# A change to a kernel

A Trainium2 kernel in Tile. Each change is traced through the code before it is run; then its result is given, and at the end why.

## The inputs

From the reference program:

~~~python
D_MODEL = 1024
BATCH = 1
SEQ = 256
DEPTH = 2
GRID_W = 64
CTX_LEN = 256
CHUNK = 64
CONV_K = 7
EPS = 1e-6
F32 = jnp.float32
M_HEADS = 16
M_HEAD_DIM = 64
M_INNER = M_HEADS * M_HEAD_DIM
M_GROUPS = 2
M_STATE = 128
M_CONV_DIM = M_INNER + 2 * M_GROUPS * M_STATE
M_IN = M_INNER + M_CONV_DIM + 2 * M_HEADS
R_HEADS = 16
R_HEAD_DIM = 64
R_W = R_HEADS * R_HEAD_DIM
R_DECAY_LORA = 64
R_AAA_LORA = 64
R_GATE_LORA = 160
R_IN = 3 * R_W + 2 * R_DECAY_LORA + 2 * R_AAA_LORA + R_GATE_LORA
R_GN_EPS = 64e-5
G_HEADS = 8
G_HEAD_DIM = 128
G_W = G_HEADS * G_HEAD_DIM
G_IN = 4 * G_W + 4 * G_HEADS
R_OFF = M_IN
G_OFF = R_OFF + R_IN
GATE_OFF = G_OFF + G_IN
N_IN = GATE_OFF + 3 * D_MODEL
D_FF = 4 * D_MODEL
kernel_name = 'hybrid_ssd_rwkv7_gdn_prefix_dit'
_first_inputs = setup_inputs
_narrow_inputs = setup_inputs
~~~

The reference program's inputs, by name, type and shape:

~~~text
x: float32 [1, 256, 1024]
c: float32 [1, 1024]
ctx: float32 [1, 256, 1024]
c_ctx: float32 [1024]
ada_w: float32 [2, 1024, 6144]
ada_b: float32 [2, 6144]
norm1_g: float32 [2, 1024]
norm2_g: float32 [2, 1024]
final_g: float32 [1024]
w_in: float32 [2, 1024, 13280]
m_conv_w: float32 [2, 7, 1536]
m_conv_b: float32 [2, 1536]
m_a_log: float32 [2, 2, 16]
m_dt_bias: float32 [2, 2, 16]
m_d: float32 [2, 16]
m_norm_g: float32 [2, 1024]
r_mu: float32 [2, 3488]
r_w0: float32 [2, 2, 1024]
r_w2: float32 [2, 2, 64, 1024]
r_a0: float32 [2, 2, 1024]
r_a2: float32 [2, 2, 64, 1024]
r_g2: float32 [2, 160, 1024]
r_k_k: float32 [2, 1024]
r_k_a: float32 [2, 1024]
r_r_k: float32 [2, 16, 64]
r_ln_g: float32 [2, 1024]
r_ln_b: float32 [2, 1024]
g_conv_w: float32 [2, 7, 3072]
g_a_log: float32 [2, 2, 8]
g_dt_bias: float32 [2, 2, 8]
g_norm_g: float32 [2, 128]
w_bm: float32 [2, 1024, 1024]
w_br: float32 [2, 1024, 1024]
w_bg: float32 [2, 1024, 1024]
w_out: float32 [2, 1024, 1024]
w_ff1: float32 [2, 1024, 4096]
w_ff2: float32 [2, 4096, 1024]
~~~

## The kernel

This version passes the check below. Parts that the changes do not touch are left out, as marked.

~~~python
import math
from contextlib import ExitStack
import concourse.bass as bass
import concourse.tile as tile
from concourse import mybir
from concourse.masks import make_identity
F32 = mybir.dt.float32
F32R = mybir.dt.float32r
AF = mybir.ActivationFunctionType
ALU = mybir.AluOpType
AX = mybir.AxisListType
D = 1024
T = 512
NL = 2
# ... lines 15 to 17 left out
GATE_OFF = 10208
# ... lines 19 to 21 left out
def weave(*parts):
    live = [[g, n, 0] for g, n in parts]
    while live:
        p = min(live, key=lambda e: (e[2] + 0.5) / e[1])
        p[2] += 1
        try:
            next(p[0])
        except StopIteration:
            live.remove(p)
            continue
        yield
def drain(g):
    for _ in g:
        pass
class Hybrid:
    def __init__(self, tc, ins, out, dbg=None):
        self.tc, self.nc, self.ins, self.out, self.dbg = tc, tc.nc, ins, out, dbg
# ... lines 39 to 41 left out
    def pool(self, name, bufs=1, space=None):
# ... lines 43 to 46 left out
    def act(self, out, in_, func, bias=0.0, scale=1.0, **kw):
        return self.nc.scalar.activation(out, in_, func, bias=bias, scale=scale, **kw)
    def tt(self, out, a, b, op=ALU.mult, eng=None):
        return (eng or self.nc.vector).tensor_tensor(out=out, in0=a, in1=b, op=op)
    def ts(self, out, a, s1, op0=ALU.mult, s2=None, op1=None, eng=None):
        e = eng or self.nc.vector
        if op1 is None:
            return e.tensor_scalar(out=out, in0=a, scalar1=s1, scalar2=None, op0=op0)
        return e.tensor_scalar(out=out, in0=a, scalar1=s1, scalar2=s2, op0=op0, op1=op1)
    def stt(self, out, a, s, b, op0=ALU.mult, op1=ALU.mult):
        return self.nc.vector.scalar_tensor_tensor(out=out, in0=a, scalar=s, in1=b, op0=op0, op1=op1)
    def mm(self, out, lhsT, rhs, start=True, stop=True, **kw):
        return self.nc.tensor.matmul(out, lhsT, rhs, start=start, stop=stop, **kw)
    def tr(self, out, in_):
        p = in_.shape[0]
        return self.nc.tensor.transpose(out, in_, self.ident[:p, :p])
    def dma(self, out, in_):
        return self.nc.sync.dma_start(out=out, in_=in_)
    def load(self, out, in_):
        return self.nc.sync.dma_start(out=out, in_=in_)
    def gen(self, shape=None, name="gen"):
        return self.ps.tile(shape or [128, 512], F32, tag="gen", name=name)
    def ggen(self, shape, name):
        return self.sp.tile(shape, F32, tag="ggen", name=name, bufs=1)
    def mmt(self, name="mm"):
        return self.mp.tile([128, T], F32, tag="mm", name=name)
# ... lines 73 to 77 left out
        self.tt(out, in_, e, ALU.pow, eng=self.nc.gpsimd)
    def consts(self, sp):
        nc, cp = self.nc, self.cp
        self.ident = cp.tile([128, 128], F32, name="ident")
# ... lines 82 to 85 left out
        gp = nc.gpsimd
# ... lines 87 to 91 left out
        self.mmask = cp.tile([128, 64], F32, name="mmask")
# ... lines 93 to 123 left out
        rows = sp.tile([128, 128], F32, name="crows")
        I = self.ins
        for li in range(NL):
# ... lines 127 to 129 left out
        ps = self.gen([128, 128], "bps")
# ... lines 131 to 136 left out
    def wblock(self, src, n=128, eng=None):
# ... lines 138 to 140 left out
            raw = self.wp.tile([128, kk, n], F32, tag="wraw", name="wraw", bufs=self.raw_bufs)
# ... lines 142 to 145 left out
    def split(self, pool, raw, shape, tag, eng=None):
# ... lines 147 to 149 left out
        self.tt(lo, raw, hi.bitcast(F32), ALU.subtract, eng=eng)
        return hi, lo
    def gemm(self, ps, w, a, t0=0, t1=T, m=128):
        ahi, alo = a
        n = 0
        for k, (whi, wlo) in enumerate(w):
# ... lines 156 to 158 left out
    def proj(self, li, col, m=128, t0=0, eng=None):
        w = self.wblock(self.ins["w_in"][li][:, col : col + m], m, eng)
        ps = self.mmt("pj")
        self.gemm(ps[0:m, t0:], w, self.h, t0, T, m)
        return ps
    def cond(self, p):
# ... lines 165 to 167 left out
        rows = p.tile([16, 128], F32, name="crw")
# ... lines 169 to 173 left out
        self.act(t, raw, AF.Tanh, scale=0.5)
# ... lines 175 to 178 left out
    def ada(self, li, blocks, pool):
# ... lines 180 to 183 left out
        for b in blocks:
# ... lines 185 to 192 left out
            S = pool.tile([128, 128], F32, tag="adaS", name="adaS", bufs=2)
# ... lines 194 to 200 left out
    def token_rms(self, x, pool, t0, n=1.0 / D):
        nc = self.nc
        acc = self.gen(name="nacc")
        for k in range(8):
            sq = pool.tile([128, T], F32, tag="nsq", name="nsq", bufs=3)
# ... lines 206 to 224 left out
    def norm_h(self, li, which, x, pool, t0=0, perm=False, rb=None):
# ... lines 226 to 229 left out
        B = mt[:, 3 * which]
        hhi = self.hp.tile([128, 8, T], F32R, tag="hhi", name="hhi")
        hlo = self.hp.tile([128, 8, T], F32R, tag="hlo", name="hlo")
        if rb is None:
            rb = self.token_rms(x, pool, t0)
        for k in range(8):
            t = pool.tile([128, T], F32, tag="nt", name="nt", bufs=3)
            for m, a in ((1, 0), (0, 256)):
# ... lines 238 to 241 left out
                src, hi, lo = t[:, sl], hhi[:, k, sl], hlo[:, k, sl]
                if perm and m == 0:
                    src = src.rearrange("p (r c) -> p c r", r=4)
# ... lines 245 to 249 left out
    def params(self, li, pp):
        nc, I = self.nc, self.ins
        pt = self.lp.tile([128, 4, 128], F32, name="ptab")
        rows = pp.tile([128, 4, 128], F32, name="prows")
        nc.gpsimd.memset(rows, 0.0)
        self.pc = {}
# ... lines 256 to 278 left out
        ps = self.gen(name="pps")
# ... lines 280 to 295 left out
    def scalars(self, li, sp):
        nc, I = self.nc, self.ins
# ... lines 298 to 301 left out
        with nc.allow_non_contiguous_dma(reason="a few columns"):
# ... lines 303 to 311 left out
        ps = self.mmt("sps")
# ... lines 313 to 328 left out
        self.act(e, e, AF.Exp, scale=-1.0)
# ... lines 330 to 365 left out
        last = sp.tile([64, 8], F32, name="slast")
# ... lines 367 to 384 left out
        for R, tk in ((R1, self.tokA), (R2, self.tokB)):
# ... lines 386 to 393 left out
        self.csM = lp.tile([128, 8, 16], F32, name="csM")
        self.dtM = lp.tile([128, 8, 16], F32, name="dtM")
        self.wM = lp.tile([128, 8, 16], F32, name="wM")
        for R, tk in ((cs[0:64], self.csM), (dt, self.dtM), (el, self.wM)):
            pt = self.gen(name="spm")
            for c in range(8):
                dup = sp.tile([64, 2, 64], F32, tag="sdup", name="sdup", bufs=2)
# ... lines 401 to 409 left out
    def shift_mix(self, ps, ti, out, m=128, t0=0):
        nc = self.nc
        s0 = t0 // 256
        u = self.rp.tile([128, 2, 258], F32, tag="smu", name="smu")
# ... lines 414 to 416 left out
        if isinstance(out, list):
            parts = [(out[s], ps[0:m, 256 * s : 256 * s + 256], u[0:m, s, 0:256]) for s in range(s0, 2)]
        else:
            o = out[0:m, t0:].rearrange("p (s t) -> p s t", s=2 - s0)
            parts = [(o, ps[0:m, t0:].rearrange("p (s t) -> p s t", s=2 - s0), u[0:m, s0:, 0:256])]
# ... lines 422 to 427 left out
    def rwkv_lora(self, li, gp):
        nc, I = self.nc, self.ins
        f = lambda ap: ap.bitcast(F32)
        a, b = slice(0, 64), slice(64, 128)
        LS = []
        gt = lambda: gp.tile([128, T], F32, tag="gt", name="gt")
        for i in range(2):
# ... lines 435 to 439 left out
            S = gp.tile([128, 2, T], F32R, tag=f"LS{i}", name="LS")
# ... lines 441 to 446 left out
        for hp in range(8):
# ... lines 448 to 463 left out
    def rwkv_gates(self, li, gp):
        nc, I = self.nc, self.ins
        t0 = 256 if li == NL - 1 else 0
# ... lines 467 to 508 left out
        Y = pool.tile([128, 8, 32], F32, tag="invY", name="invY", bufs=2 if tag == "rO" else 1)
# ... lines 510 to 522 left out
    def rwkv_proj(self, li, hp):
        nc, I, rp = self.nc, self.ins, self.rp
        last = li == NL - 1
        R = {}
        tiles = lambda tag: [rp.tile([128, 256], F32, tag=tag, name=tag, bufs=3) for _ in range(2)]
        for nm, i in (("k", 1), ("v", 2), ("r", 0)):
# ... lines 529 to 533 left out
            if nm == "k":
                R["kkn"] = kx = tiles("kkn")
                ps = self.gen([128, 4, 2], "kss")
                for q in range(2):
                    sq = rp.tile([128, 256], F32, tag="t3", name="ksq")
# ... lines 539 to 557 left out
    def rwkv_prep(self, li, hp, q):
        nc, rp = self.nc, self.rp
        skip = q == 0 and li == NL - 1
# ... lines 561 to 567 left out
        S = {}
        cs = rp.tile([128, 2, 256], F32, tag="rcs", name="rcs")
# ... lines 570 to 581 left out
        PP = rp.tile([128, 2, 8, 33], F32, tag="PP", name="PP")
# ... lines 583 to 588 left out
        self.act(PI, PP, AF.Exp, scale=HALF_W)
        self.act(PP, PP, AF.Exp, scale=-HALF_W)
# ... lines 591 to 596 left out
        S.update(W=W, PC=PC)
        for e in range(2):
            p = slice(64 * e, 64 * e + 64)
            eng = nc.gpsimd if e else None
# ... lines 601 to 641 left out
        if not skip:
# ... lines 643 to 645 left out
            pb = self.gen([128, 256], "bon")
# ... lines 647 to 666 left out
    def rwkv_inv(self, S, q, U):
# ... lines 668 to 679 left out
        XT = rp.tile([128, 8, 32], F32, tag="XT", name="XT", bufs=2)
# ... lines 681 to 685 left out
    def rwkv_scan(self, li, hp, q, S, Unext):
        nc, rp = self.nc, self.rp
        skip = q == 0 and li == NL - 1
        U, W, KT, XT, PC = S["U"], S["W"], S["KT"], S["XT"], S["PC"]
        sl = slice(256 * q, 256 * q + 256)
        A = [self.sp.tile([128, 512], F32, tag="sc", name=f"rA{d}") for d in range(2)]
        for s in range(8):
            cc = (s, 7 - s)
            for d in range(2):
# ... lines 695 to 699 left out
                Z = rp.tile([128, 64], F32, tag="Z", name="Z", bufs=2)
# ... lines 701 to 736 left out
        gT = rp.tile([128, 256], F32, tag="gT", name="gT")
# ... lines 738 to 744 left out
        self.ts(st[:, 0], st[:, 0], 1.0 / 64)
        self.tt(y, y, st[:, 0].unsqueeze(2).to_broadcast([128, 4, 64]), ALU.subtract)
        ys = rp.tile([128, 4, 64], F32, tag="ryT", name="rys")
        self.act(ys, y, AF.Square)
        nc.vector.tensor_reduce(out=st[:, 1], in_=ys, axis=AX.X, op=ALU.add)
        self.ts(st[:, 1], st[:, 1], 1.0 / 64, ALU.mult, 64e-5, ALU.add)
        self.rsqrt(st[:, 2], st[:, 1], 4)
        self.tt(y, y, st[:, 2].unsqueeze(2).to_broadcast([128, 4, 64]))
        yield
        py = self.gen([128, 256], "ryT")
        for j in range(2):
            self.tr(py[:, 128 * j : 128 * j + 128], yf[:, 128 * j : 128 * j + 128])
        yT = rp.tile([128, 256], F32, tag="ryT", name="ryT")
        self.act(yT, py, AF.Identity, bias=self.pc["r_ln_b"][:, hp : hp + 1], scale=self.pc["r_ln_g"][:, hp : hp + 1])
        self.tt(yT, yT, S["bT"], ALU.add, eng=nc.gpsimd)
        self.tt(yT, yT, gT, eng=nc.gpsimd)
        self.dma(self.yD[li][1][128 * hp : 128 * hp + 128, sl], yT)
        yield
    def rwkv_chain(self, li):
        units = [(hp, q) for hp in range(8) for q in range(2)]
        n = len(units)
# ... lines 766 to 770 left out
        yield from self.rwkv_proj(li, 0)
        for i in range(n + 2):
            parts = []
            if 1 <= i <= n:
                hp, q = units[i - 1]
                inv = self.rwkv_inv(St[i - 1], q, Us[q])
                next(inv)
            if i >= 2:
                hp, q = units[i - 2]
                parts.append((self.rwkv_scan(li, hp, q, St[i - 2], Us[1]), self.N_RS))
            if 1 <= i <= n:
                parts.append((inv, self.N_RI))
            if i < n:
                hp, q = units[i]
                parts.append((self.rwkv_prep(li, hp, q), self.N_RA))
                if q == 1 and hp < 7:
                    parts.append((self.rwkv_proj(li, hp + 1), self.N_RP))
            yield from weave(*parts)
            if i < n:
                St[i] = self.S1
    def conv(self, ps, w, b, out, pool, t0=0):
        nc, n_act = self.nc, self.n_act
        s0 = t0 // 256
        ns = 2 - s0
        x = pool.tile([128, 2, 262], F32, tag="cin", name="cin")
        nc.gpsimd.memset(x[:, s0:, 0:3], 0.0)
        nc.gpsimd.memset(x[:, s0:, 259:262], 0.0)
        nc.scalar.copy(x[:, s0:, 3:259], ps[:, t0:].rearrange("p (s t) -> p s t", s=ns))
        xs = lambda k: x[:, s0:, k : k + 256]
        pa = None
        for i in range(n_act):
            pi = pool.tile([128, 2, 256], F32, tag="cpr", name="cpr", bufs=2)
            if i or b is None:
                self.act(pi[:, s0:], xs(6 - i), AF.Copy, scale=w(6 - i))
            else:
                self.act(pi[:, s0:], xs(6 - i), AF.Identity, bias=b, scale=w(6 - i))
            if i:
                self.tt(pa, pa, pi[:, s0:], ALU.add, eng=nc.gpsimd)
            else:
                pa = pi[:, s0:]
        acc = pa
        for k in range(0, 7 - n_act):
            self.stt(acc, xs(k), w(k), acc, ALU.mult, ALU.add)
        self.act(xs(0), acc, AF.Tanh)
        self.stt(out[:, t0:].rearrange("p (s t) -> p s t", s=ns), xs(0), 1.0, acc, ALU.add, ALU.mult)
    def zsilu(self, li, col, out, t0, pool):
        ps = self.proj(li, col, 128, t0)
        t = pool.tile([128, T], F32, tag="cpr", name="zt", bufs=2)
        self.act(t[:, t0:], ps[:, t0:], AF.Tanh, scale=0.5)
        self.stt(out[:, t0:], t[:, t0:], 1.0, ps[:, t0:], ALU.add, ALU.mult)
    def gdn_conv(self, li, ti, dst, a=0):
        ps = self.proj(li, G_OFF + 128 * ti, 128, a)
        yield
        self.conv(ps, lambda k: self.gconv_col(k, ti), None, dst, self.gp, a)
        yield
    def gdn_ss(self, x, a, tag, bufs=1):
        gp = self.gp
        ps = self.ggen([128, 4], "gss")
        sq = gp.tile([128, T], F32, tag="gsq", name="gsq")
        self.act(sq[:, a:], x[:, a:], AF.Square)
        for j in range(a // 128, 4):
            self.mm(ps[:, j : j + 1], sq[:, 128 * j : 128 * j + 128], self.ones[:, 0:1])
        se = gp.tile([128, 4], F32, tag=tag, name=tag, bufs=bufs)
        self.ts(se[:, a // 128 :], ps[:, a // 128 :], EPS, ALU.add)
        return se
    N_GA = 24
    def gdn_prep(self, li, h):
        nc, gp = self.nc, self.gp
        t0 = 256 if li == NL - 1 else 0
        j0 = t0 // 128
        KQ = gp.tile([128, 2, T], F32, tag="KQ", name="KQ", bufs=2)
# ... lines 842 to 844 left out
        bb = lambda ap, n: ap.unsqueeze(2).to_broadcast([128, ap.shape[1], n])
        E = gp.tile([128, 2, 4, 64], F32, tag="gE", name="gE", bufs=2)
        E2 = gp.tile([128, 4, 64], F32, tag="gE2", name="gE2")
        for hf in range(2):
            src = self.csG[li][hf, 16 + h : 64 : 32].rearrange("d t l -> d (t l)").unsqueeze(0).to_broadcast([64, 2, 256])
            self.load(E[64 * hf : 64 * hf + 64].rearrange("p d t l -> p d (t l)"), src)
        yield from self.gdn_conv(li, 8 + h, KQ[:, 0])
        for d in range(2):
            ct = bb(self.tokA[:, :, row(d)], 64)
            if d == 1:
                self.tt(E2, E[:, d], ct, ALU.max)
                self.tt(E2, ct, E2, ALU.subtract)
            self.tt(E[:, d], E[:, d], ct, ALU.min)
            self.tt(E[:, d], E[:, d], ct, ALU.subtract)
        self.act(E, E, AF.Exp)
        self.act(E2, E2, AF.Exp)
# ... lines 861 to 869 left out
        self.ts(ncc, cc, -1.0)
        yield
        pg = self.ggen([128, 4, 64], "ggr")
        for c in range(8):
            o = slice(64 * (c % 2), 64 * (c % 2) + 64)
            kc = KQ[:, 0, 64 * c : 64 * c + 64]
            self.mm(pg[o, c // 2], kc, kc)
        Mt = gp.tile([128, 2, 4, 64], F32, tag="gMt", name="gMt")
        for d in range(2):
            self.tt(Mt[:, d], pg, E2 if d else E[:, 0])
# ... lines 880 to 889 left out
        def rest():
            yield from self.gdn_conv(li, h, KQ[:, 1], t0)
            sq = self.gdn_ss(KQ[:, 1], t0, "gsk")
            self.rsqrt(qs[:, j0:], sq[:, j0:], 4 - j0)
            self.ts(qs[:, j0:], qs[:, j0:], 128.0**-0.5)
            for d in range(2):
                ed = E[:, d, j0:]
                self.tt(ed, ed, self.gmask[:, d].unsqueeze(1).to_broadcast([128, 4 - j0, 64]), eng=nc.gpsimd)
            yield
            pg = self.ggen([128, 4, 64], "ggr")
            for c in range(t0 // 64, 8):
                o = slice(64 * (c % 2), 64 * (c % 2) + 64)
# ... lines 902 to 915 left out
        XT = self.gXT[h % 2]
# ... lines 917 to 946 left out
    N_GB = 4
    def gdn_prep2(self, li, h):
        nc, gp = self.nc, self.gp
        t0 = 256 if li == NL - 1 else 0
        KQ, V = self.G
# ... lines 952 to 959 left out
        KE = gp.tile([128, 2, 4, 128], F32, tag="gKE", name="gKE")
# ... lines 961 to 965 left out
        self.Gs.update(nv=nv, KE=KE, KQ=KQ)
        yield
    N_GS = 8
    def gdn_scan(self, li, h, S_):
        nc, gp = self.nc, self.gp
        last = li == NL - 1
        t0 = 256 if last else 0
        nv, KE, E, KQ, XT, cc, qs = (S_[n] for n in ("nv", "KE", "E", "KQ", "XT", "cc", "qs"))
        S = gp.tile([128, 2, 128], F32, tag="gS", name="gS")
        nc.gpsimd.memset(S, 0.0)
        F = [self.sp.tile([128, 4, 128], F32, tag="gsc", name=f"gF{d}") for d in range(2)]
        osb = gp.tile([128, 4, 128], F32, tag="gos", name="gos")
        for q in range(2):
            skip = q == 0 and last
            for s in range(4):
                R = gp.tile([128, 128], F32, tag="gR", name="gR")
                VP = gp.tile([128, 128], F32, tag="gVP", name="gVP", bufs=2)
                for d in range(2):
                    c = 4 * q + (s if d == 0 else 3 - s)
                    t, hf = c // 2, c % 2
                    o, cl = slice(64 * hf, 64 * hf + 64), slice(64 * c, 64 * c + 64)
# ... lines 987 to 989 left out
                    self.mm(f[o, 0], KQ[:, 0, cl], S[:, d])
                    if not skip:
                        self.mm(f[o, 1], KQ[:, 1, cl], S[:, d])
                    nec = self.necs[o, d, t, h : h + 1]
                    self.stt(R[o], f[o, 0], nec, nv[o, t], ALU.mult, ALU.add)
                    self.mm(f[o, 0], XT[o, 4 * d + t], R[o])
                    if d == 0:
                        self.act(VP[o], f[o, 0], AF.Copy, scale=cc[o, 0, t : t + 1])
                    else:
                        nc.scalar.copy(VP[o], f[o, 0])
                    if not skip:
                        self.mm(f[o, 3], E[o, d, t], VP[o])
                    if not (q == 1 and s == 3):
                        self.mm(f[:, 2], KE[o, d, t], VP[o])
                        e0 = self.ELB[:, r_, c : c + 1]
                        self.stt(S[:, d], S[:, d], e0, f[:, 2], ALU.mult, ALU.add)
                    if not skip:
                        if s < 2:
                            self.act(osb[o, t], f[o, 1], AF.Copy, scale=ec)
# ... lines 1009 to 1013 left out
    N_GF = 4
    def gdn_finish(self, li, h):
        nc, gp = self.nc, self.gp
        t0 = 256 if li == NL - 1 else 0
        osb, qs = self.Go
        zs = gp.tile([128, T], F32, tag="gzs", name="gzs")
# ... lines 1020 to 1023 left out
        sq = gp.tile([128, 4, 128], F32, tag="gsq", name="gosq")
        self.act(sq[:, j0:], ob, AF.Square)
        st = gp.tile([128, 3, 4], F32, tag="gst", name="gst")
        a, b, c = (st[:, i, j0:] for i in range(3))
        nc.vector.tensor_reduce(out=a, in_=sq[:, j0:], axis=AX.X, op=ALU.add)
# ... lines 1029 to 1031 left out
        self.ts(a, a, EPS, ALU.add)
        self.rsqrt(c, a, n)
        self.tt(c, c, qv)
        yield
        self.tt(ob, ob, c.unsqueeze(2).to_broadcast([128, n, 128]))
        yield
        py = self.ggen([128, 4, 128], "gyT")
        for t in range(j0, 4):
            self.tr(py[:, t], osb[:, t])
        yT = gp.tile([128, T], F32, tag="gsq", name="gyT")
# ... lines 1042 to 1061 stand in the diff
        for X in self.gXT:
            self.nc.gpsimd.memset(X, 0.0)
        for h in range(9):
            scan = self.gdn_scan(li, h - 1, self.Gs) if h else None
            if h == 0:
                yield from self.gdn_prep(li, 0)
            elif h < 8:
                yield from weave((scan, self.N_GS), (self.gdn_prep(li, h), self.N_GA))
# ... lines 1070 to 1152 stand in the diff
                        self.tt(v8(o), v8(P[d]), self.tokB[:, 2 * q + c // 2, r0 : r0 + 8].unsqueeze(2).to_broadcast([128, 8, 64]))
                        offs.append((c // 2, o))
                if not (q == 1 and s == 3):
                    pst = self.sp.tile([128, 512], F32, tag="sc", name="mst")
                    self.mm(pst, Bt[64 * d : 64 * d + 64, c], xw[64 * d : 64 * d + 64, c])
                    el = self.ELB[:, 32 * d + 8 * g : 32 * d + 8 * g + 8, 4 * q + c].unsqueeze(2).to_broadcast([128, 8, 64])
# ... lines 1159 to 1192 stand in the diff
            self.ts(yt, yt, ss[:, 1:2], ALU.mult, 0.5, ALU.mult)
            yield
# ... lines 1195 to 1210 stand in the diff
            nc.scalar.copy(yhi[:, k, t0:], y[:, t0:])
            self.tt(ylo[:, k, t0:], y[:, t0:], yhi[:, k, t0:].bitcast(F32), ALU.subtract)
            if k % 4 == 3:
                yield
        for n in range(8):
            tg = bp.tile([128, T], F32, tag="tg", name="tg", bufs=2)
            c = 1024 * m + 128 * n
            self.load(tg[:, t0:], self.tD[li][c : c + 128, t0:])
            w = self.wblock(I[wn][li][:, 128 * n : 128 * n + 128], 128, eng())
            ps = self.mmt("yp")
            self.gemm(ps[:, t0:], w, (yhi, ylo), t0, T)
            dst = mixed[:, n, t0:] if first else tg[:, t0:]
            self.stt(dst, tg[:, t0:], 1.0, ps[:, t0:], ALU.add, ALU.mult)
            if not first:
                self.tt(mixed[:, n, t0:], mixed[:, n, t0:], tg[:, t0:], ALU.add)
            yield
    N_G = 10
    def residual(self, li, which, x, n, ps, t0):
        for m, a in ((1, 0), (0, 256)):
            if a >= t0:
                g = self.modT[:, li, 16 + 24 * which + n, m : m + 1]
                xs = x[:, n, a : a + 256]
                self.stt(xs, ps[:, a : a + 256], g, xs, ALU.mult, ALU.add)
# ... lines 1234 to 1241 stand in the diff
                    continue
                src, hi, lo = (z[:, k, a : a + 256] for z in (mixed, mhi, mlo))
                if li % 2 == 1 and a:
                    src = src.rearrange("p (c r) -> p r c", r=4)
                    hi, lo = (z.rearrange("p (r c) -> p r c", r=4) for z in (hi, lo))
                nc.scalar.mul(hi, src, 0.5)
                self.stt(lo, src, 0.5, hi.bitcast(F32), ALU.mult, ALU.subtract)
        yield
        for n in range(8):
            w = self.wblock(I["w_out"][li][:, 128 * n : 128 * n + 128], 128, eng())
            ps = self.mmt("op")
            self.gemm(ps[:, t0:], w, (mhi, mlo), t0, T)
            self.residual(li, 0, x, n, ps, t0)
            yield
    def mlp(self, li, x, mp, eng):
        nc, I = self.nc, self.ins
        t0 = 256 if li == NL - 1 else 0
        h = self.norm_h(li, 1, x, mp, t0)
        yield
        for g in range(4):
            fhi, flo = [], []
            for n in range(8):
                w = self.wblock(I["w_ff1"][li][:, 1024 * g + 128 * n : 1024 * g + 128 * n + 128], 128, eng())
# ... lines 1265 to 1271 left out
                nc.scalar.copy(fh[:, t0:], r[:, t0:])
                self.tt(fl[:, t0:], r[:, t0:], fh[:, t0:].bitcast(F32), ALU.subtract)
                fhi.append(fh)
                flo.append(fl)
                yield
            for n in range(8):
                w = self.wblock(I["w_ff2"][li][1024 * g : 1024 * g + 1024, 128 * n : 128 * n + 128], 128, eng())
                ps = self.mmt("f2")
                i = 0
                for k, (whi, wlo) in enumerate(w):
                    for a, b in ((whi, fhi), (whi, flo), (wlo, fhi)):
                        self.mm(ps[:, t0:], a, b[k][:, t0:], start=(i == 0), stop=(i == 23))
# ... lines 1284 to 1287 left out
    def load_x(self, pool):
# ... lines 1289 to 1291 left out
        self.dma(raw[:, 0:2], self.ins["ctx"][0].rearrange("(j p) d -> p j d", p=128))
        self.dma(raw[:, 2:4], self.ins["x"][0].rearrange("(j p) d -> p j d", p=128))
        yield
        for k in range(8):
            ps = self.gen(name="xT")
            for j in range(4):
                self.tr(ps[:, 128 * j : 128 * j + 128], raw[:, j, 128 * k : 128 * k + 128])
            nc.vector.tensor_copy(x[:, k], ps)
        self.x = x
    def final(self, x, pool):
        nc = self.nc
        rows = pool.tile([8, 128], F32, name="fgr")
        self.dma(rows, self.ins["final_g"].rearrange("(r p) -> r p", p=128))
        pg = self.gen([128, 8], "fgp")
        self.tr(pg, rows)
# ... lines 1307 to 1310 left out
        for k in range(8):
# ... lines 1312 to 1314 left out
            for j in range(2):
                self.tr(ps[:, 128 * j : 128 * j + 128], xs[:, 128 * j : 128 * j + 128])
            nc.scalar.copy(out[:, :, 128 * k : 128 * k + 128], ps[:, 0:256].rearrange("p (j c) -> p j c", j=2))
        for j in range(2):
            self.dma(self.out[0, 128 * j : 128 * j + 128], out[:, j])
    def run(self):
        nc, tc = self.nc, self.tc
        dbg = self.dbg or {}
        which = dbg.get("mix", "rgm")
        stop = dbg.get("stop")
        with ExitStack() as ctx:
            self.dp = ctx.enter_context(tc.tile_pool(name="dram", bufs=4, space=bass.MemoryType.DRAM))
            dp1 = ctx.enter_context(tc.tile_pool(name="dram1", bufs=1, space=bass.MemoryType.DRAM))
            self.cp = ctx.enter_context(self.pool("consts"))
            self.hp = ctx.enter_context(self.pool("hp"))
            dt = lambda shp, nm: [dp1.tile(shp, F32, name=f"{nm}{i}") for i in range(NL)]
# ... lines 1331 to 1336 stand in the diff
            self.condD = dp1.tile([128, 8, 32], F32, name="condD")
            self.yinit = dp1.tile([128, 8, 32], F32, name="yinitD")
            self.ps = ctx.enter_context(self.psum("ps", 2))
            lay = [ExitStack() for _ in range(NL)]
            wr = [ExitStack() for _ in range(NL)]
            def open_layer(li):
                self.lp = lay[li].enter_context(self.pool(f"lp{li}"))
                wp = wr[li].enter_context(self.pool(f"wr{li}", 3))
                return wp
            wp = open_layer(0)
            with self.pool("nx") as p, self.psum("mn", 2) as self.mp:
# ... lines 1348 to 1351 left out
                drain(lx)
                x = self.x
                rb = self.token_rms(x, p, 0)
                drain(self.ada(0, range(4), p))
# ... lines 1356 to 1358 left out
                self.dma(xD, x)
            for li in range(dbg.get("layers", NL)):
                with lay[li] as s:
                    with ExitStack() as s2:
# ... lines 1363 to 1368 left out
                        self.ig = s2.enter_context(self.pool(f"ig{li}"))
                        self.rp = s2.enter_context(self.pool(f"rp{li}"))
                        rc = self.rwkv_chain(li) if "r" in which else iter(())
                        with self.pool(f"pre{li}") as pre:
                            def first():
                                yield from self.rwkv_lora(li, pre)
                                yield from weave((self.rwkv_gates(li, pre), 8), (itake(rc, 16), 16))
# ... lines 1376 to 1382 stand in the diff
                    def eng():
                        flip[0] += 1
                        return nc.vector if li == NL - 1 and flip[0] % 3 == 0 else nc.gpsimd
                    with ExitStack() as s2:
                        self.raw_bufs, self.wk, self.n_act = 2, 8, 2
                        self.wp = s2.enter_context(self.pool(f"wm{li}", 2))
                        self.sp = s2.enter_context(self.psum(f"sq{li}", 4))
                        self.mp = s2.enter_context(self.psum(f"mq{li}", 2))
                        bp = s2.enter_context(self.pool(f"bp{li}"))
                        self.jp = s2.enter_context(self.pool(f"jp{li}"))
                        mc = self.mamba_chain(li) if "m" in which else iter(())
                        if stop == f"mix{li}":
                            drain(mc)
                            for m in range(3):
                                self.dump(f"y{li}_{m}", self.yD[li][m])
                            return
                        def two():
                            yield from self.merge(li, 1, "w_br", bp, mixed, True, eng)
                            yield from self.merge(li, 2, "w_bg", bp, mixed, False, eng)
                        drain(weave((mc, 2 * self.N_M), (two(), 2 * self.N_G)))
                    with ExitStack() as s2:
# ... lines 1404 to 1408 left out
                        self.dma(x, xD)
                        bp = s2.enter_context(self.pool(f"bo{li}"))
                        ap = s2.enter_context(self.pool(f"ad{li}"))
                        ad = self.ada(0, range(4, 12), ap) if li == 0 else iter(())
                        drain(weave((self.merge(li, 0, "w_bm", bp, mixed, False, eng), self.N_G), (ad, 8)))
                        drain(self.w_out(li, x, mixed, bp, eng))
                        self.dump(f"x1_{li}", x)
                        self.dma(xD, x)
                if li < NL - 1:
                    wp = open_layer(li + 1)
                with ExitStack() as s2:
# ... lines 1420 to 1423 left out
                    self.dma(x, xD)
# ... lines 1425 to 1427 left out
                    if li < NL - 1:
                        self.params(li + 1, ap)
                    drain(weave((self.mlp(li, x, mp, eng), self.N_F), (ad, 12)))
                    self.dump(f"x2_{li}", x)
                    if li < NL - 1:
                        self.dma(xD, x)
# ... lines 1434 to 1443 left out
_INS = ["x", "c", "ctx", "c_ctx", "ada_w", "ada_b", "norm1_g", "norm2_g", "final_g", "w_in",
        "m_conv_w", "m_conv_b", "m_a_log", "m_dt_bias", "m_d", "m_norm_g",
# ... lines 1446 to 1449 left out
def kernel(**inputs):
    import numpy as _np
    import concourse.bacc as _bacc
    from concourse.bass_utils import run_bass_kernel_spmd as _run
# ... lines 1454 to 1464 left out
~~~

## The check

Each version is built for the chip and then run in the instruction-level simulator with its race detector on. The run must end, and the outputs must be finite and agree with the reference within bounds. A version can fail by a data race, a semaphore race, a deadlock, NaN or inf, wrong values, a read of memory that it has not written, or a refusal by the build. The simulator fills memory that was never written with NaN and refuses most reads of bytes that still belong to an earlier tile. Tile gives a tile its slot at its first write; tiles of one tag take their slots in the order in which the code first writes them, while other ready work may be reordered; a deadlock over slots is found when the kernel is built.

## Change 1, to the kernel above

~~~diff
--- before.py
+++ after.py
@@ -1042,20 +1042,36 @@
         self.stt(yT[:, t0:], py.rearrange("p t v -> p (t v)")[:, t0:], self.pc["g_norm_g"][:, 0:1], zs[:, t0:], ALU.mult, ALU.mult)
         self.dma(self.yD[li][2][128 * h : 128 * h + 128, t0:], yT[:, t0:])
         yield
+    N_AH = 44
     def ahead(self, li):
         nc, gp = self.nc, self.gp
         t0 = 256 if li == NL - 1 else 0
-        for i in range(32):
-            o = gp.tile([128, T], F32, tag="gzs", name="ahead")
-            if i % 4 == 3:
-                n = i // 4
+        todo = []
+        for i in range(8):
+            todo += [("t", 3 * i + j) for j in range(3)] + [("z", i)] + [("c", 3 * i // 2 + j) for j in range(1 + i % 2)]
+        for kind, n in todo:
+            new = lambda: gp.tile([128, T], F32, tag="gzs", name="ahead")
+            rows = slice(128 * n, 128 * n + 128)
+            if kind == "z":
+                o = new()
                 self.zsilu(li, 128 * n, o, t0, gp)
-                self.dma(self.zD[li][128 * n : 128 * n + 128, t0:], o[:, t0:])
+                self.dma(self.zD[li][rows, t0:], o[:, t0:])
+            elif kind == "t":
+                ps = self.proj(li, GATE_OFF + 128 * n, 128, t0)
+                o = new()
+                self.act(o[:, t0:], ps[:, t0:], AF.Tanh, scale=0.5)
+                self.dma(self.tD[li][rows, t0:], o[:, t0:])
             else:
-                n = 3 * (i // 4) + i % 4
-                ps = self.proj(li, GATE_OFF + 128 * n, 128, t0)
-                self.act(o[:, t0:], ps[:, t0:], AF.Tanh, scale=0.5)
-                self.dma(self.tD[li][128 * n : 128 * n + 128, t0:], o[:, t0:])
+                a = t0 if n >= 10 else 0
+                ps = self.proj(li, 1024 + 128 * n, 128, a)
+                yield
+                o = new()
+                self.conv(ps, lambda k: self.pc["mconv"][:, 12 * k + n : 12 * k + n + 1], self.pc["m_conv_b"][:, n : n + 1], o, gp, a)
+                if n < 10:
+                    for d in range(2):
+                        self.dma(self.dupD[li][rows, :, d], o.rearrange("p (c l) -> p c l", l=64))
+                if n < 8 or n >= 10:
+                    self.dma(self.xcD[li][rows, t0:], o[:, t0:])
             yield
     def gdn_chain(self, li):
         self.gXT = [self.gp.tile([128, 8, 64], F32, name=f"gXT{i}") for i in range(2)]
@@ -1070,83 +1086,96 @@
             else:
                 yield from scan
             yield from weave(*([(self.gdn_prep2(li, h), self.N_GB)] if h < 8 else []), *([(self.gdn_finish(li, h - 1), self.N_GF)] if h else []))
-    N_M = 50
+    N_M = 36
     def mamba_chain(self, li):
-        for g in range(2):
-            yield from self.mamba_group(li, g)
-    def mamba_group(self, li, g):
-        nc, I, jp = self.nc, self.ins, self.jp
-        last = li == NL - 1
-        t0 = 256 if last else 0
-        X = jp.tile([128, 4, T], F32, tag="mX", name="mX")
-        B = jp.tile([128, T], F32, tag="mB", name="mB")
-        C = jp.tile([128, T], F32, tag="mC", name="mC")
-        for ti, dst, a in [(8 + g, B, 0)] + [(4 * g + i, X[:, i], 0) for i in range(4)] + [(10 + g, C, t0)]:
-            ps = self.proj(li, 1024 + 128 * ti, 128, a)
-            yield
-            self.conv(ps, lambda k, ti=ti: self.pc["mconv"][:, 12 * k + ti : 12 * k + ti + 1], self.pc["m_conv_b"][:, ti : ti + 1], dst, jp, a)
-            yield
-        Dd = jp.tile([128, 8], F32, tag="mD", name="mD")
-        self.dma(Dd, I["m_d"][li][8 * g : 8 * g + 8].unsqueeze(0).to_broadcast([128, 8]))
-        H = jp.tile([128, 2, 512], F32, tag="mH", name="mH")
-        nc.gpsimd.memset(H, 0.0)
-        self.mzs = None
-        for q in range(2):
-            yield from self.mamba_seq(li, g, q, X, B, C, Dd, H, q == 0 and last)
-    def mamba_seq(self, li, g, q, X, B, C, Dd, H, skip_out):
+        units = [(g, q) for g in range(2) for q in range(2)]
+        yield from self.mamba_prep(li, *units[0])
+        for i, (g, q) in enumerate(units):
+            S = self.mS
+            parts = [(self.mamba_seq(li, g, q, S), 8)]
+            if i + 1 < len(units):
+                parts.append((self.mamba_prep(li, *units[i + 1]), 7))
+            yield from weave(*parts)
+    def mamba_prep(self, li, g, q):
         nc, jp = self.nc, self.jp
+        skip = q == 0 and li == NL - 1
         t0 = 256 * q
         h8 = slice(8 * g, 8 * g + 8)
-        xd = None if skip_out else jp.tile([128, 4, 512], F32, tag="mxd", name="mxd")
-        xw = jp.tile([128, 4, 512], F32, tag="mxw", name="mxw")
-        Bt = jp.tile([128, 4, 128], F32, tag="mBt", name="mBt")
+        v8 = lambda ap: ap.rearrange("p (h d) -> p h d", h=8)
+        XX = jp.tile([128, 4, 4, 128], F32, tag="mXX", name="mXX")
+        BB = jp.tile([128, 4, 128], F32, tag="mBB", name="mBB")
+        tl = lambda shape, tag, b=2: jp.tile(shape, F32, tag=tag, name=tag, bufs=b)
+        S = self.mS = {}
+        dD, xD = self.dupD[li], self.xcD[li]
+        self.load(BB, dD[1024 + 128 * g : 1152 + 128 * g, 4 * q : 4 * q + 4].rearrange("p c d l -> p (c d l)"))
+        for i in range(4):
+            o = 512 * g + 128 * i
+            self.load(XX[:, i], dD[o : o + 128, 4 * q : 4 * q + 4].rearrange("p c d l -> p (c d l)"))
+        if not skip:
+            C, X, Z, E, xd = tl([128, 256], "mC"), tl([128, 4, 256], "mX"), tl([128, 4, 256], "mZ"), tl([128, 8, 4, 64], "mE"), tl([128, 4, 512], "mxd")
+            S.update(C=C, X=X, Z=Z, E=E, xd=xd)
+            for d in range(2):
+                src = self.csD[li][32 * d + 8 * g : 32 * d + 8 * g + 8, t0 : t0 + 256].unsqueeze(0).to_broadcast([64, 8, 256])
+                self.load(E[64 * d : 64 * d + 64].rearrange("p h c l -> p h (c l)"), src)
+            self.load(C, xD[1280 + 128 * g : 1408 + 128 * g, t0 : t0 + 256])
+            for D_, t in ((xD, X), (self.zD[li], Z)):
+                self.load(t, D_[512 * g : 512 * g + 512, t0 : t0 + 256].rearrange("(i p) t -> p i t", p=128))
+        yield
+        xw, Bt = tl([128, 4, 512], "mxw"), tl([128, 4, 128], "mBt")
+        S.update(xw=xw, Bt=Bt)
         pb = self.gen([128, 4, 128], "mbt")
-        v8 = lambda ap: ap.rearrange("p (h d) -> p h d", h=8)
-        dupl = lambda ap: ap.unsqueeze(1).to_broadcast([128, 2, 64])
         for c in range(4):
-            tc0 = t0 + 64 * c
-            dup = jp.tile([128, 5, 2, 64], F32, tag="mdup", name="mdup", bufs=2)
-            nc.gpsimd.tensor_copy(dup[:, 4], dupl(B[:, tc0 : tc0 + 64]))
-            nc.gpsimd.tensor_copy(dup[:, 0:4], X[:, :, tc0 : tc0 + 64].unsqueeze(2).to_broadcast([128, 4, 2, 64]))
-            self.tr(pb[:, c], dup[:, 4].rearrange("p a b -> p (a b)"))
+            self.tr(pb[:, c], BB[:, c])
+        nc.scalar.copy(Bt, pb)
+        for c in range(4):
             px = self.gen([128, 512], "mxt")
             for i in range(4):
-                self.tr(px[:, 128 * i : 128 * i + 128], dup[:, i].rearrange("p a b -> p (a b)"))
+                self.tr(px[:, 128 * i : 128 * i + 128], XX[:, i, c])
             self.tt(v8(xw[:, c]), v8(px), self.wM[:, 4 * q + c, h8].unsqueeze(2).to_broadcast([128, 8, 64]))
-            if not skip_out:
+            if not skip:
                 self.tt(v8(xd[:, c]), v8(px), self.dtM[:, 4 * q + c, h8].unsqueeze(2).to_broadcast([128, 8, 64]))
             yield
-        nc.scalar.copy(Bt, pb)
-        if not skip_out:
-            E = jp.tile([128, 8, 4, 64], F32, tag="mE", name="mE")
+        if skip:
+            return
+        cst = self.csM[:, 4 * q : 4 * q + 4, h8].rearrange("p c h -> p h c").unsqueeze(3).to_broadcast([128, 8, 4, 64])
+        self.tt(E, E, cst, ALU.min)
+        self.tt(E, E, cst, ALU.subtract)
+        self.act(E, E, AF.Exp)
+        yield
+        pc_ = self.gen([128, 4, 64], "mcb")
+        for c in range(4):
             for d in range(2):
-                src = self.csD[li][32 * d + 8 * g : 32 * d + 8 * g + 8, t0 : t0 + 256].unsqueeze(0).to_broadcast([64, 8, 256])
-                self.dma(E[64 * d : 64 * d + 64].rearrange("p h c l -> p h (c l)"), src)
-            cst = self.csM[:, 4 * q : 4 * q + 4, h8].rearrange("p c h -> p h c").unsqueeze(3).to_broadcast([128, 8, 4, 64])
-            self.tt(E, E, cst, ALU.min)
-            yield
-            self.tt(E, E, cst, ALU.subtract)
-            self.act(E, E, AF.Exp)
-            yield
-            pc_ = self.gen([128, 4, 64], "mcb")
-            for c in range(4):
-                tc0 = t0 + 64 * c
-                for d in range(2):
-                    self.mm(pc_[64 * d : 64 * d + 64, c], B[:, tc0 : tc0 + 64], C[:, tc0 : tc0 + 64])
-            cb = jp.tile([128, 4, 64], F32, tag="mcb", name="mcb")
-            self.tt(cb, pc_, self.mmask.unsqueeze(1).to_broadcast([128, 4, 64]))
-            self.tt(E.rearrange("p h c l -> p h (c l)"), E.rearrange("p h c l -> p h (c l)"), cb.rearrange("p c l -> p (c l)").unsqueeze(1).to_broadcast([128, 8, 256]))
-            yield
+                self.mm(pc_[64 * d : 64 * d + 64, c], BB[:, c, 0:64], C[:, 64 * c : 64 * c + 64])
+        cb = tl([128, 4, 64], "mcb", 1)
+        self.tt(cb, pc_, self.mmask.unsqueeze(1).to_broadcast([128, 4, 64]))
+        self.tt(E.rearrange("p h c l -> p h (c l)"), E.rearrange("p h c l -> p h (c l)"), cb.rearrange("p c l -> p (c l)").unsqueeze(1).to_broadcast([128, 8, 256]))
+        yield
+    def mamba_seq(self, li, g, q, S):
+        nc, jp = self.nc, self.jp
+        skip = q == 0 and li == NL - 1
+        t0 = 256 * q
+        v8 = lambda ap: ap.rearrange("p (h d) -> p h d", h=8)
+        if q == 0:
+            self.mH = H = jp.tile([128, 2, 512], F32, tag="mH", name="mH")
+            nc.gpsimd.memset(H, 0.0)
+            self.mDD = DD = jp.tile([128, 4, 128], F32, tag="mDD", name="mDD")
+            col = jp.tile([128, 4], F32, tag="mD", name="mD")
+            with nc.allow_non_contiguous_dma(reason="a column"):
+                for e in range(2):
+                    self.load(col[64 * e : 64 * e + 64], self.ins["m_d"][li][8 * g + e : 8 * g + 8 : 2].unsqueeze(0).to_broadcast([64, 4]))
+            for i in range(4):
+                self.ts(DD[:, i], self.ident, col[:, i : i + 1])
+        H, DD = self.mH, self.mDD
+        xw, Bt = S["xw"], S["Bt"]
         offs = []
         P = [None, None]
         for s in range(4):
             for d in range(2):
                 c = s if d == 0 else 3 - s
-                tc0 = t0 + 64 * c
-                if not skip_out:
+                if not skip:
                     if s % 2 == 0:
                         P[d] = self.sp.tile([128, 512], F32, tag="sc", name=f"mof{d}")
-                    self.mm(P[d][64 * (c % 2) : 64 * (c % 2) + 64], C[:, tc0 : tc0 + 64], H[:, d])
+                    self.mm(P[d][64 * (c % 2) : 64 * (c % 2) + 64], S["C"][:, 64 * c : 64 * c + 64], H[:, d])
                     if s % 2 == 1:
                         o = jp.tile([128, 512], F32, tag=f"mo{d}", name=f"mo{d}", bufs=2)
                         r0 = 32 * d + 8 * g
@@ -1159,34 +1188,32 @@
                     self.tt(v8(H[:, d]), v8(H[:, d]), el, eng=nc.gpsimd)
                     self.tt(H[:, d], H[:, d], pst, ALU.add)
             yield
-        if skip_out:
+        if skip:
             return
-        if self.mzs is None:
-            self.mzs = jp.tile([128, 4, T], F32, tag="mzs", name="mzs")
-            a = 256 if li == NL - 1 else 0
-            self.load(self.mzs[:, :, a:], self.zD[li][512 * g : 512 * g + 512, a:].rearrange("(i p) t -> p i t", p=128))
+        E, X, Z, xd = S["E"], S["X"], S["Z"], S["xd"]
         for t in range(2):
-            yt = jp.tile([128, 512], F32, tag="my", name="my")
-            px = self.gen([128, 512], "mxn")
-            tk = t0 + 128 * t
+            yt = jp.tile([128, 512], F32, tag="my", name="my", bufs=2)
+            tk = slice(128 * t, 128 * t + 128)
+            py = self.gen([128, 512], "myd")
             for i in range(4):
-                self.tr(px[:, 128 * i : 128 * i + 128], X[:, i, tk : tk + 128])
-            self.tt(v8(yt), v8(px), Dd.unsqueeze(2).to_broadcast([128, 8, 64]))
-            py = self.gen([128, 512], "myd")
-            for c in range(2):
-                for h in range(8):
-                    self.mm(py[64 * c : 64 * c + 64, 64 * h : 64 * h + 64], E[:, h, 2 * t + c], xd[:, 2 * t + c, 64 * h : 64 * h + 64])
-            self.tt(yt, yt, py, ALU.add)
-            yield
+                for c in range(2):
+                    o = slice(64 * c, 64 * c + 64)
+                    tc = slice(128 * t + 64 * c, 128 * t + 64 * c + 64)
+                    self.mm(py[o, 128 * i : 128 * i + 128], X[:, i, tc], DD[:, i], start=True, stop=False)
+                    for h in (2 * i, 2 * i + 1):
+                        hs = slice(64 * h, 64 * h + 64)
+                        self.mm(py[o, hs], E[:, h, 2 * t + c], xd[:, 2 * t + c, hs], start=False, stop=h % 2 == 1)
+            first = True
             for tt_, o in offs:
                 if tt_ == t:
-                    self.tt(yt, yt, o, ALU.add, eng=nc.gpsimd)
+                    self.tt(yt, py if first else yt, o, ALU.add)
+                    first = False
             pz = self.gen([128, 512], "mzt")
             for i in range(4):
-                self.tr(pz[:, 128 * i : 128 * i + 128], self.mzs[:, i, tk : tk + 128])
+                self.tr(pz[:, 128 * i : 128 * i + 128], Z[:, i, tk])
             self.tt(yt, yt, pz)
-            sq = jp.tile([128, 512], F32, tag="mdup", name="msq", bufs=2)
-            ss = jp.tile([128, 2], F32, tag="mss", name="mss")
+            sq = jp.tile([128, 512], F32, tag="msq", name="msq", bufs=2)
+            ss = jp.tile([128, 2], F32, tag="mss", name="mss", bufs=2)
             self.act(sq, yt, AF.Square, scale=0.5, accum_out=ss[:, 0:1])
             self.ts(ss[:, 0:1], ss[:, 0:1], 1.0 / 512, ALU.mult, EPS, ALU.add)
             self.rsqrt(ss[:, 1:2], ss[:, 0:1], 1)
@@ -1195,16 +1222,16 @@
             pT = self.gen([128, 4, 128], "myT")
             for i in range(4):
                 self.tr(pT[:, i], yt[:, 128 * i : 128 * i + 128])
-            yT = jp.tile([128, 4, 128], F32, tag="myT", name="myT")
+            yT = jp.tile([128, 4, 128], F32, tag="myT", name="myT", bufs=2)
             for i in range(4):
                 self.act(yT[:, i], pT[:, i], AF.Copy, scale=self.pc["m_norm_g"][:, 4 * g + i : 4 * g + i + 1])
-            self.dma(self.yD[li][0][512 * g : 512 * g + 512, tk : tk + 128].rearrange("(i p) t -> p i t", p=128), yT)
+            self.dma(self.yD[li][0][512 * g : 512 * g + 512, t0 + 128 * t : t0 + 128 * t + 128].rearrange("(i p) t -> p i t", p=128), yT)
             yield
     def merge(self, li, m, wn, bp, mixed, first, eng):
         nc, I = self.nc, self.ins
         t0 = 256 if li == NL - 1 else 0
-        yhi = bp.tile([128, 8, T], F32R, tag="yhi", name="yhi")
-        ylo = bp.tile([128, 8, T], F32R, tag="ylo", name="ylo")
+        yhi = self.hp.tile([128, 8, T], F32R, tag="hhi", name="yhi")
+        ylo = self.hp.tile([128, 8, T], F32R, tag="hlo", name="ylo")
         for k in range(8):
             y = bp.tile([128, T], F32, tag="yk", name="yk", bufs=2)
             self.dma(y[:, t0:], self.yD[li][m][128 * k : 128 * k + 128, t0:])
@@ -1234,8 +1261,8 @@
     def w_out(self, li, x, mixed, bp, eng):
         nc, I = self.nc, self.ins
         t0 = 256 if li == NL - 1 else 0
-        mhi = bp.tile([128, 8, T], F32R, tag="yhi", name="mhi")
-        mlo = bp.tile([128, 8, T], F32R, tag="ylo", name="mlo")
+        mhi = self.hp.tile([128, 8, T], F32R, tag="hhi", name="mhi")
+        mlo = self.hp.tile([128, 8, T], F32R, tag="hlo", name="mlo")
         for k in range(8):
             for a in (0, 256):
                 if a < t0:
@@ -1331,6 +1358,7 @@
             self.csD, self.ecsD = dt([64, T], "csD"), dt([64, T], "ecsD")
             self.csG, self.elD = dt([2, 64, 4, 64], "csG"), dt([64, 8], "elD")
             self.zD, self.tD = dt([D, T], "zD"), dt([3 * D, T], "tD")
+            self.dupD, self.xcD = dt([1280, 8, 2, 64], "dupD"), dt([1536, T], "xcD")
             self.gD, self.lD = dt([D, T], "gD"), dt([D, 4, T], "lD")
             self.yD = [[dp1.tile([D, T], F32, name=f"yD{i}_{m}") for m in range(3)] for i in range(NL)]
             xD = dp1.tile([128, 8, T], F32, name="xD")
@@ -1376,7 +1404,7 @@
                             drain(weave((self.scalars(li, pre), 24), (first(), 34)))
                         self.gp = s2.enter_context(self.pool(f"gp{li}"))
                         gc = self.gdn_chain(li) if "g" in which else iter(())
-                        drain(weave((rc, 400), (self.ahead(li), 34), (gc, 8 * (self.N_GA + self.N_GS + self.N_GB + self.N_GF))))
+                        drain(weave((rc, 400), (self.ahead(li), 34 * self.N_AH // 32 + 12), (gc, 8 * (self.N_GA + self.N_GS + self.N_GB + self.N_GF))))
                     mixed_p = s.enter_context(self.pool(f"mx{li}"))
                     mixed = mixed_p.tile([128, 8, T], F32, name="mixed")
                     flip = [0]
~~~

### Trace

1. Hunks in order.
- `ahead`: its body becomes a list of three kinds, adding twelve Mamba convolutions that use `self.mp` tag "mm", `gp` tags "cin", "cpr", "gzs", and DRAM `dupD` and `xcD`.
- `mamba_chain`, `mamba_group`: replaced by four units with a prep generator woven beside a scan. New `jp` tags are mXX, mBB, mZ, mDD and msq, with more buffers on several others.
- `mamba_seq`: reads the dict `S`, and forms the D·x term in PSUM with a diagonal `DD`.
- Output tail: `my`, `msq`, `mss`, `myT` take two buffers, and the token index is rewritten.
- `merge`, `w_out`: the hi/lo tiles move from `bp` tags yhi/ylo to `self.hp` tags hhi/hlo.
- `run`: allocates `dupD` [1280,8,2,64] and `xcD` [1536,512], and changes the weave weight.

2. List coverage. "t" gives 3i+j, i = 0..7, so 0..23. "z" gives 0..7. For "c", `3 * i // 2 + j` with `range(1 + i % 2)` gives i=0: 0; i=1: 1,2; i=2: 3; i=3: 4,5; i=4: 6; i=5: 7,8; i=6: 9; i=7: 10,11. All twelve occur once. The total is 24+8+12 = 44, which equals `N_AH`. The extra yield in each "c" gives 56, and the weight is 34*44//32+12 = 58. A weight only sets pace.

3. Who writes the DRAM bytes? For n<10, a=0, so `o` is complete and both d copies of `dupD[rows, :, d]` ([128,8,64]) are written from `o` as [128,8,64]. B is read at row 1024+128g, which is n = 8 or 9. X is read at 512g+128i, which is n = 0..7. C is read from `xcD` row 1280+128g, n = 10 or 11. In the last layer `xcD` and `zD` hold only columns 256 on. Are columns 0..255 read there? Those loads sit under `if not skip`, and skip is true for q=0, so only t0=256 is read. `ahead` is drained before the Mamba scope is opened, and all writes go through DRAM tiles that Tile tracks.

4. DMA shapes. `self.load(BB, dD[...].rearrange("p c d l -> p (c d l)"))` has a destination [128,4,128] and a source [128,512]. Both hold 512 elements per partition in the same order c, d, l, and each is contiguous in a row, so the bytes are right: chunk c lands in `BB[:, c]` with its 64 tokens twice. `XX[:, i]` is the same case. Would the builder refuse unequal shapes with equal counts? The Trainium skill does not say, and no printed line decides it. This remains a risk and not a finding.

5. Slots in `ahead`. The conv kind holds its "mm" PSUM tile over a yield, as `gdn_conv` does. "cin" has one slot and "gzs" one. Can a cycle form? It needs a holder of "mm" whose consumer queues for "cin" behind a conv that itself waits for that "mm" slot. Take `ahead` holding slot 0. It resumes about once in 320/58 = 5.5 steps of the GDN chain, so a GDN proj and conv can be traced in between. That GDN proj needs another slot, which comes from a rwkv tile. The rwkv consumer `shift_mix` uses `rp` tag "smu" and not "cin", so it drains independently. The number of slots in this phase is left out; with two or more this path moves on.

6. "gzs" against `gdn_finish`. `zs` lives over several yields there. A conv in `ahead` traced in between takes "cin", finishes its reads of `ps` in `nc.scalar.copy`, then waits at its last `stt` for the "gzs" slot. The printed rest of `gdn_finish` needs gsq, gst and ggen, not "cin". `o = new()` comes after the yield, and a slot is given at first write, so nothing is held early. No cycle is seen.

7. Order of `mS`. In `mamba_chain`, `S = self.mS` is taken before the weave, and the next prep rebinds `self.mS = {}` to a fresh dict. The scan keeps the old one. Of the tiles living across units, C, X, Z, E, xd, xw, Bt have two buffers each. XX and BB have one: the next unit's loads wait for the last transposes and C·B matmuls of the unit before, whose prep is wholly traced by then. Unit 0 in the last layer makes no E or xd, and its scan returns before reading them.

8. PSUM in prep and scan. Each "gen" tile (`pb`, `px`, `pc_`) is filled and read before a yield. In the tail, `py`, `pz` and `pT` are each consumed before a third is needed. "sc" keeps mof0, mst, mof1, mst in four slots, as the printed context has it.

9. The new accumulation. For i and c, `start=True` writes partitions 64c..64c+63, columns 128i..128i+127. Then h=2i and h=2i+1 add into the two 64-column halves. By the Trainium skill's PSUM page, a first matmul clears bits of the whole bank on the quadrants it writes, but not data. At i=1, c=0 the bits of i=0 on quadrants 0,1 are cleared, yet that sum is already complete. The c=1 group is on quadrants 2,3. No open group is cut. Only odd h carries `stop`; the same page says last_mm has no observable effect.

10. Values of the diagonal. `col[64e:...]` takes `m_d[8g+e : 8g+8 : 2]`, four values, so `col[64e+r, i]` is D of head 8g+2i+e. Channel block i holds local heads 2i and 2i+1 in that order. `X.T @ DD[:, i]` is x·D in token-by-channel form, equal to the old `px * Dd`.

11. The offset additions. `offs` gets t=0 from d=0,s=1 (c=1), t=1 from d=1,s=1 (c=2), t=1 from d=0,s=3 and t=0 from d=1,s=3 (c=0). So each t has two entries. The first reads `py` (PSUM) and `o` (SBUF) on VectorE, one PSUM input, which is legal. `yt` is therefore always written before it is multiplied by `pz`.

12. Row and token indices. `Z[:, i, tk]` uses local tokens 128t in a 256-wide tile, and the store uses t0+128t. In the C·B product, `BB[:, c, 0:64]` equals the old B slice. All are consistent. `tc` shadows only a local name.

13. `hp` reuse. `merge` writes "hhi"/"hlo" while Mamba runs. Does anything still read `self.h`? The new `mamba_prep` and `mamba_seq` call no `proj`, so the last readers are in the earlier phase. Merges 1, 2, 0 and `w_out` use the tiles in sequence, then `norm_h` takes them anew. Shape and dtype are identical.

14. SBUF. New `jp` in KiB: XX 8, BB 2, C 2, X 8, Z 8, E 16, xd 16, xw 16, Bt 4, cb 1, H 4, DD 2, mo 8, my 4, msq 4, myT 4 = 107. Old: X 8, B 2, C 2, H 4, xd 8, xw 8, Bt 2, mdup 5, E 8, cb 1, mo 8, mzs 8, my 2, myT 2, cin 2, cpr 4 = 74. Growth is about 33, and `bp` gives back 32. The full total cannot be formed, since const and layer tiles are left out. Net growth near 1 KiB is small.

15. Weighing. No certain fault was found. The riskiest new accesses are the flat loads into BB and XX, right by bytes and open only on a builder rule, then the PSUM tile held over a yield, closed by `shift_mix` not using "cin". The `DD` accumulation is closed by its sequential groups. The forecast is a pass, with a build refusal the main remaining doubt.

Verdict before the run: it passes the check (chance of passing: 73 in 100).

### Result

The version deadlocked.

~~~text
DeadlockException: Deadlock detected!
Tile invY_9288 (needed by I-9290, InstDMACopy from kernel.py::66) is waiting for a slot of tag 'invY' (without tag= or offset=, a tile's tag is its name) of pool 'ig0' (bufs=1); all of that tag's slots are held by invY_7710.
Tile smu_8742 (needed by I-8743, InstMemset from kernel.py::414) is waiting for a slot of tag 'smu' (without tag= or offset=, a tile's tag is its name) of pool 'rp0' (bufs=1); all of that tag's slots are held by smu_8080.
Tile cin_7432 (needed by I-7433, InstMemset from kernel.py::796) is waiting for a slot of tag 'cin' (without tag= or offset=, a tile's tag is its name) of pool 'gp0' (bufs=1); all of that tag's slots are held by cin_7409.
Tile pj_7324 (needed by I-7325, InstMatmult from kernel.py::59) is waiting for a slot of tag 'mm' of pool 'mp0' (bufs=1); all of that tag's slots are held by pj_7182.
Tile whi_7632 (needed by I-7634, InstTensorCopy from kernel.py::149) is waiting for a slot of tag 'whi' (without tag= or offset=, a tile's tag is its name) of pool 'wr0' (bufs=3); all of that tag's slots are held by whi_7314, whi_7320, whi_7626.
Tile wraw_7736 (needed by I-7737, InstDMACopy from kernel.py::64) is waiting for a slot of tag 'wraw' (without tag= or offset=, a tile's tag is its name) of pool 'wr0' (bufs=2); all of that tag's slots are held by wraw_7630, wraw_7730.
Tile PP_10392 (needed by I-10393, InstMemset from kernel.py::584) is waiting for a slot of tag 'PP' (without tag= or offset=, a tile's tag is its name) of pool 'rp0' (bufs=1); all of that tag's slots are held by PP_9396.
Tile gT_9996 (needed by I-9997, InstDMACopy from kernel.py::66) is waiting for a slot of tag 'gT' (without tag= or offset=, a tile's tag is its name) of pool 'rp0' (bufs=1); all of that tag's slots are held by gT_9027.
[cut]
~~~

## Trying a fix

In `mp0` tag 'mm' has one slot. `pj_7324` waits for `pj_7182`, and `cin_7432` waits for `cin_7409` in `gp0`. The numbers fit two crossing convolutions. One generator traces `proj` (`pj_7182`) and yields. The other traces its own `proj` (`pj_7324`) and its convolution (`cin_7409`), then the first traces `cin_7432`. `pj_7182` is freed only by the `nc.scalar.copy` into `cin_7432`, while `cin_7409` needs `pj_7324`: a cycle. Likely `ahead` is first, since it resumes rarely; its new `yield` sets this off. The other printed waits look like followers, and the message is cut. One repair is to make the 'mm' and 'cin' orders agree. The `yield` in `gdn_conv` permits the mirror order, so both go; a second 'cin' tag would cost SBUF.

~~~diff
--- before.py
+++ after.py
@@ -821,5 +821,4 @@
     def gdn_conv(self, li, ti, dst, a=0):
         ps = self.proj(li, G_OFF + 128 * ti, 128, a)
-        yield
         self.conv(ps, lambda k: self.gconv_col(k, ti), None, dst, self.gp, a)
         yield
@@ -1065,5 +1064,4 @@
                 a = t0 if n >= 10 else 0
                 ps = self.proj(li, 1024 + 128 * n, 128, a)
-                yield
                 o = new()
                 self.conv(ps, lambda k: self.pc["mconv"][:, 12 * k + n : 12 * k + n + 1], self.pc["m_conv_b"][:, n : n + 1], o, gp, a)
@@ -1405,5 +1403,5 @@
                         self.gp = s2.enter_context(self.pool(f"gp{li}"))
                         gc = self.gdn_chain(li) if "g" in which else iter(())
-                        drain(weave((rc, 400), (self.ahead(li), 34 * self.N_AH // 32 + 12), (gc, 8 * (self.N_GA + self.N_GS + self.N_GB + self.N_GF))))
+                        drain(weave((rc, 400), (self.ahead(li), 34 * self.N_AH // 32), (gc, 8 * (self.N_GA + self.N_GS + self.N_GB + self.N_GF))))
                     mixed_p = s.enter_context(self.pool(f"mx{li}"))
                     mixed = mixed_p.tile([128, 8, T], F32, name="mixed")
~~~

Each projection and its convolution are now traced in one step, so 'cin' tiles follow the order of their 'mm' tiles and the crossing cannot occur in either direction. `ahead` has 44 yields, and its weight becomes 34*44//32 = 46. No bytes are added. The altered weave moves other tiles in the trace, and `N_GA` still exceeds its yields, which only sets pace. The flat DMA shapes remain untested, hidden so far by the deadlock. Chance of passing: 77 in 100.

The patched version passed the check.

The run confirms that the patched version passes the check; it was not run on a chip. The patch cures the cycle. Both `yield`s went together, so neither removal is proven alone, and the run does not test the weight apart. The statement that `N_GA` still exceeds its yields rests partly on left-out lines. Given up is the gap in the trace between projection and convolution. A separate "cin" tag for `ahead`, untried, is another place to mend.

## Why change 1 failed

The deciding rule is in the statement of the check: a tile takes its slot at its first write, and tiles of one tag are first written in code order. Two tags held by the same pair of generators cannot cross when the generators first write their tiles in the same order in both. Before the change `ahead` never called `conv`, so in `gp0` only GDN used "cin", and the gap in `gdn_conv` could not let another convolution in front of its own.

On a chip. The build stops while the instructions are being ordered, so no program exists and nothing reaches a chip.

The trace in hindsight. Step 5 built the right scene and let it go: "with two or more this path moves on". The case of one slot was never followed, and "That GDN proj needs another slot, which comes from a rwkv tile" was assumed.

Printed lines bound the count. PSUM has 8 banks. `self.psum("ps", 2)` takes two for "gen", the pair `rA{d}` needs two "sc" tiles, the pair `gF{d}` needs two "gsc" tiles, and "ggen" has `bufs=1`. That makes 7, so "mm" has at most one, and the message gives `bufs=1` for it.

The step also tested `shift_mix` and "smu", when the two users of "cin" were `gdn_conv` and `ahead`. Step 6 takes for granted that a conv "takes "cin", finishes its reads of `ps`", which fails when an earlier conv holds "cin" and its own projection still waits for the "mm" slot. Step 15 repeats the false closure "`shift_mix` not using "cin"". The flat loads doubted in step 4 remain in the patched version, which passed.

To carry over. When a change gives a second woven generator a `yield` between filling a PSUM tile and the conv that frees it, count the PSUM banks left for that tag and trace the other generator's whole projection and conv inside the gap, listing both tags in first-write order.
